# A change to a kernel

A Trainium2 kernel in raw Bass. Each change is traced through the code before it is run; then its result is given, and at the end why.

## The inputs

From the reference program:

~~~python
D_MODEL = 1024
BATCH = 1
SEQ = 512
DEPTH = 1
CHUNK = 64
Q_BLOCK = 128
ROPE_THETA = 500000.0
EPS = 1e-6
NEG = -1e30
MLA_HEADS = 8
MLA_Q_LORA = 384
MLA_KV_LORA = 256
MLA_NOPE = 64
MLA_ROPE = 32
MLA_V = 64
DSA_HEADS = 8
DSA_HEAD_DIM = 64
DSA_ROT = DSA_HEAD_DIM // 4
IDX_HEADS = 8
IDX_DIM = 64
IDX_ROT = IDX_DIM // 4
DSA_TOPK_MAX = 256
N_GROUPS = 8
EXPERTS_PER_GROUP = 4
N_EXPERTS = N_GROUPS * EXPERTS_PER_GROUP
EXPERT_FF = 256
TOPK_IN_GROUP = 2
IN_SIZES = (
    MLA_Q_LORA,
    MLA_KV_LORA,
    MLA_ROPE,
    DSA_HEADS * DSA_HEAD_DIM,
    DSA_HEADS * DSA_HEAD_DIM,
    DSA_HEADS * DSA_HEAD_DIM,
    IDX_HEADS * IDX_DIM,
    IDX_DIM,
    IDX_HEADS,
    D_MODEL,
    D_MODEL,
)
IN_WIDTH = sum(IN_SIZES)
N_META = 16
CONV_WIDTH = D_MODEL
CONV_KERNEL = 31
RWKV_HEAD = 64
RWKV_HEADS = D_MODEL // RWKV_HEAD
RWKV_WIDTH = RWKV_HEADS * RWKV_HEAD
DECAY_LORA = 64
ICLR_LORA = 64
GATE_LORA = 160
D_FF = 2816
FFN_KERNEL = 3
ALPHA = (2.0 * DEPTH) ** 0.25
def setup_inputs(seed=0):
    out = dict(first_inputs(seed))
    for name, value in second_inputs(seed + 1).items():
        if name != "x":
            out[name + "_2"] = value
    return out
def setup_inputs(seed=0):
    import zlib
    import numpy as np
    out = dict(_drawn_inputs(seed))
    spreads = {}
    factors = {'mla_q_norm_g': 2.944, 'b_router_group': 2.857, 'b_router_expert': 3.609}
    for name, (base, spread) in spreads.items():
        noise = np.random.default_rng([zlib.crc32(name.encode()), seed]).standard_normal(out[name].shape)
        drawn = base * np.exp(spread * noise) if base else spread * noise
        out[name] = __import__('jax').numpy.asarray(drawn.astype(out[name].dtype))
    for name, factor in factors.items():
        out[name] = (out[name] * factor).astype(out[name].dtype)
    return out
~~~

## The kernel

This version passes the check below. Parts that the changes do not touch are left out, as marked.

~~~python
from contextlib import ExitStack
import numpy as np
import concourse.bass as bass
from concourse import mybir
F32 = mybir.dt.float32
F32R = mybir.dt.float32r
ALU = mybir.AluOpType
ACT = mybir.ActivationFunctionType
AX = mybir.AxisListType.X
P = 128
D = 1024
KD = D // P
T1 = 512
META = 16
T2 = T1 + META
T3 = T1 + 4
O3 = T2 - T3
RING = 4
# ... lines 19 to 22 left out
HEADS = 8
NOPE, ROPE_D = 64, 32
HD = 64
# ... lines 26 to 33 left out
CH = 64
SLAB_COUNTS = [
# ... lines 36 to 51 left out
PARAM_COLS = [
    ("norm_mix_g", 8), ("mla_q_norm_g", 3), ("mla_kv_norm_g", 2), ("norm_ffn_g", 8), ("final_norm_g", 8),
# ... lines 54 to 60 stand in the diff
    PCOL[_name] = _n
    _n += _c
N_PARAMS = _n
CONST0 = [("ident", P), ("mean1024", P), ("ones64", P), ("mean64", P), ("eps", 4)]
# ... lines 65 to 77 left out
EPS_RMS, EPS_LN, EPS_GN = 0, 1, 2
# ... lines 79 to 95 left out
        half = rot // 2
# ... lines 97 to 116 left out
    c2 = np.zeros((P, N2), f)
# ... lines 118 to 129 left out
    full = np.zeros((kt * P, nt, P), w.dtype)
# ... lines 131 to 142 left out
def lay_out(a):
# ... lines 144 to 176 left out
    slabs = np.concatenate([s[name] for name, _ in SLAB_COUNTS])
# ... lines 178 to 183 left out
    cols = {n: col(a[n]) for n in ("norm_mix_g", "mla_q_norm_g", "mla_kv_norm_g", "norm_ffn_g", "final_norm_g")}
    for n in ("ln_in_g", "ln_in_b", "b_gate", "conv_dw_b", "conv_ln_g", "conv_ln_b", "w0", "a0", "k_k", "k_a",
              "r_k", "lnx_g", "lnx_b", "ln1_g", "ln1_b", "ln2_g", "ln2_b"):
        cols[n] = col(a[n + "_2"])
    cols["mu"] = col(mu)
    cols["conv_dw"] = a["conv_dw_2"][0].reshape(TAPS, 8, P).transpose(2, 1, 0).reshape(P, -1)
# ... lines 190 to 196 stand in the diff
    c0, c1, c2 = shape_constants()
    return {
        "x_t": np.ascontiguousarray(a["x"][0].reshape(T1, 8, P).transpose(2, 1, 0)),
# ... lines 200 to 211 stand in the diff
        first_sems = []
        def sem(name, first=None):
            count[0] += 1
            if first is None:
                return top.enter_context(nc.semaphore(name))
            first_sems.append(nc.alloc_semaphore(name=name))
            return first_sems[-1]
        def sbt(ctx, name, shape, dt=F32):
            return ctx.enter_context(nc.sbuf_tensor(name, shape, dt))
        def block():
            return nc.Block(no_gpsimd_drain=True)
# ... lines 223 to 226 left out
        moe_d = nc.dram_tensor("moe_rows", [T1 + P, D], F32, kind="Internal").ap()
        acc = [top.enter_context(nc.psum_tensor(f"acc{j}", [P, 2, 512], F32)) for j in range(4)]
        ring = [sbt(top, f"ring{j}", [P, 1024]) for j in range(RING)]
        par = sbt(top, "par", [P, N_PARAMS])
# ... lines 231 to 234 left out
        def link(e, eng, ins):
            c = chains[e]
            c[1] += 1
            ins.then_inc(c[0], 1)
            eng.wait_ge(c[0], c[1])
        def k0(name, n=P, at=0):
            return c0[:, C0[name] + at:C0[name] + at + n]
        def pcol(name, k, rows=P):
            return par[0:rows, PCOL[name] + k:PCOL[name] + k + 1]
        def A(j, t, rows=P, r0=0):
            n = len(halves(t))
            return acc[j][r0:r0 + rows, 0:n, 0:t // n]
# ... lines 247 to 252 left out
        def load_slabs(sp, name=None):
# ... lines 254 to 267 left out
        hi_made, lo_made = sem("slab_hi_made"), sem("slab_lo_made")
        x_hi, x_lo, x_count = sem("x_hi_made"), sem("x_lo_made"), [0]
        x_scaled, x_full, fin_count = sem("x_scaled"), sem("x_full"), [0]
        split_rank = {}
# ... lines 272 to 275 left out
        def slab_range(*names):
            table = dict(SLAB_COUNTS)
            return [SLAB0[m] + i for m in names for i in range(table[m])]
        class Weights:
# ... lines 280 to 288 left out
            def act(self, act, n):
# ... lines 290 to 295 left out
                if n - self.depth >= self.first:
                    act.wait_ge(*freed_by[n - self.depth])
                nc.scalar.activation(self.hi[n % self.depth][:, :], ring[n % RING][:, :], ACT.Copy).then_inc(hi_made, 1)
            def pool(self, pool, n):
                if self.next_low is not None and n < self.next_low:
                    return
# ... lines 302 to 307 stand in the diff
                self.act(act, n)
# ... lines 309 to 317 left out
            def all_pool(self, pool, names):
                for n in slab_range(*names):
                    self.pool(pool, n)
                pool.wait_ge(lo_made, split_rank[n] + 1)
            def wait(self, pe, n):
                pe.wait_ge(lo_made, split_rank[n] + 1)
                return self.hi[n % self.depth], self.lo[n % self.depth]
        class Operand:
# ... lines 326 to 329 left out
            def start(self, x, finish=None):
                self.x, self.base, self.finish = x, x_count[0], finish
                x_count[0] += self.kt
                if finish:
                    self.fin = fin_count[0]
                    fin_count[0] += self.kt
            def act(self, act, first=0, end=None):
                for k in range(first, end or self.kt):
# ... lines 338 to 340 left out
                    scaling, func, gain, bias = self.finish
# ... lines 342 to 348 left out
            def low(self, dve, k):
                dve.wait_ge(x_hi, self.base + k + 1)
                if self.finish:
                    dve.wait_ge(x_full, self.fin + k + 1)
                nc.vector.tensor_tensor(self.lo[:, k, :], self.x(k), self.hi[:, k, :].bitcast(F32),
                                        ALU.subtract).then_inc(x_lo, 1)
# ... lines 355 to 420 left out
        def normalize(tag, src, dst, kt, t, mean, gain, bias=None, eps=EPS_RMS, func=None, sent=None, left=None, enter=None, split=None):
# ... lines 422 to 427 left out
            with ExitStack() as ctx:
# ... lines 429 to 431 left out
                with block() as b:
                    if enter:
                        @b.sync
                        def _(sp):
                            enter[0](sp)
# ... lines 437 to 454 left out
                        def _(pool):
                            for n in split[0].ahead(split[1]):
                                split[0].pool(pool, n)
                    @b.scalar
                    def _(act):
# ... lines 460 to 472 left out
                        nc.scalar.activation(fold(std[:, :], t), A(1, t), ACT.Sqrt,
                                             bias=k0("eps", 1, eps)).then_inc(rooted, 1)
                        if centre and not left:
                            for k in range(kt):
                                wait(act, scaled, k + 1)
                                ins = nc.scalar.activation(dst(k), dst(k), func or ACT.Identity, scale=gain(k),
                                                           bias=bias(k))
# ... lines 480 to 482 left out
                    def _(dve):
# ... lines 484 to 492 left out
                        elif centre:
                            wait(dve, centred, kt)
                            wait(dve, squared, kt)
                            for k in range(kt):
                                nc.vector.tensor_tensor(dst(k), dst(k), rstd[:, :], ALU.mult).then_inc(scaled, 1)
                        else:
                            for k in range(kt):
                                nc.vector.scalar_tensor_tensor(out=dst(k), in0=src(k), scalar=gain(k),
                                                               in1=rstd[:, :], op0=ALU.mult, op1=ALU.mult)
                    if sent:
                        @b.sync
                        def _(sp):
                            done, stored, to = sent
                            for k in range(kt):
# ... lines 507 to 515 stand in the diff
                    return c1[:, C1[name] + at:C1[name] + at + n]
                h = sbt(c1x, "h", [P, KD, T1])
                c0_here = sem("c0_here", True)
                x_here = [sem(f"x_here{k}", True) for k in range(KD)]
                def load(sp):
                    sp.dma_start(c0[:, :], const0).then_inc(c0_here, 16)
                    for k in range(KD):
                        sp.dma_start(xt[:, k, :], x_t[:, k, :]).then_inc(x_here[k], 16)
                    sp.dma_start(par[:, :], params_d).then_inc(loaded, 16)
                    load_slabs(sp)
                    sp.dma_start(c1[:, :], const1).then_inc(c1_here, 16)
                    sp.wait_ge(loaded, 16)
# ... lines 528 to 532 left out
                with ExitStack() as mix:
                    mix_rstd = sbt(mix, "mix_rstd", [P, T1])
                    normalize("mix", lambda k: xt[:, k, :], lambda k: h[:, k, :], KD, T1, k0("mean1024"),
                              None, left=mix_rstd, enter=(load, arrived))
# ... lines 537 to 609 stand in the diff
            vb = sbt(att, "vb", [P, 4, 512])
            wi = sbt(att, "wi", [P, 4, HEADS])
# ... lines 612 to 616 left out
            def rotated(dve, swapped, sined, cosed, roped, i, x, kind, prod):
# ... lines 618 to 620 left out
                nc.vector.tensor_tensor(prod[i % 2][0:rows, :], prod[i % 2][0:rows, :],
                                        k1("sin96" if kind else "sin64", T1)[0:rows, :], ALU.mult).then_inc(sined, 1)
                nc.vector.tensor_tensor(x, x, k1("cos96" if kind else "cos64", T1)[0:rows, :], ALU.mult).then_inc(cosed, 1)
                dve.wait_ge(sined, i + 1)
                dve.wait_ge(cosed, i + 1)
                nc.vector.tensor_tensor(x, x, prod[i % 2][0:rows, :], ALU.add).then_inc(roped, 1)
# ... lines 627 to 631 left out
            with ExitStack() as px:
                hx = Operand(px, "in", KD, T1)
# ... lines 634 to 729 left out
                    def _(pool):
                        w.all_pool(pool, in_names + ["v_b"])
                    @b.sync
                    def _(sp):
                        load_slabs(sp, "v_b")
# ... lines 735 to 800 left out
                    def _(pool):
                        w.all_pool(pool, g_names)
                    @b.sync
                    def _(sp):
                        load_slabs(sp, "g_b")
# ... lines 806 to 836 left out
                def _(dve):
                    for i in range(8):
                        dve.wait_ge(up_out, i + 1)
                        rotated(dve, swapped, sined, cosed, roped, i, qa[0:96, i, :], 1, prod)
                @b.gpsimd
                def _(pool):
                    for hd in range(HEADS):
                        link("pool", pool, nc.gpsimd.tensor_copy(ka[64:96, hd, :], kr[64:96, :]))
                @b.sync
                def _(sp):
                    load_slabs(sp, "w_uv")
# ... lines 848 to 862 left out
                def _(pe):
                    pe_tiles(pe, w, "w_o_a", 4, KD, ax, T1, oy_ready, oy_out)
                    pe_tiles(pe, w, "w_o_b", 4, KD, bx, T1, oy_ready, oy_out, first=8)
                @b.scalar
                def _(act):
                    w.begin(act, ["w_o_a"], ax, bx)
                    w.all_act(act, ["w_o_a", "w_o_b"])
                    for n in w.ahead("w_out"):
                        w.act(act, n)
# ... lines 872 to 888 left out
                def _(pool):
                    w.all_pool(pool, ["w_o_a", "w_o_b"])
                    for n in w.ahead("w_out"):
                        w.pool(pool, n)
                @b.sync
                def _(sp):
                    load_slabs(sp, "w_o_b")
# ... lines 896 to 910 left out
                        nc.tensor.matmul(acc[1][64:96, 1, :], k0("mean1024", 32), sq[k % 4][:, :], start=(k == 0),
                                         stop=(k == KD - 1)).then_inc(tallied, 1)
# ... lines 913 to 929 left out
                def _(dve):
                    yx.dve(dve)
                    for i in range(8):
                        dve.wait_ge(xo_ready, i + 1)
                        nc.vector.tensor_tensor(xt[:, i, :], xt[:, i, :], acc[i % 4][:, 0, :],
                                                ALU.add).then_inc(xo_out, 1)
                @b.gpsimd
                def _(pool):
                    w.all_pool(pool, ["w_out"])
                @b.sync
                def _(sp):
                    load_slabs(sp, "w_out")
        attend_sems = [sem("att_" + n, True) for n in ("s_ready", "s_out", "probs", "scaled", "pt_ready", "pt_out", "o_ready", "o_out")]
        def attend(kinds, w):
            s_ready, s_out, probs, scaled, pt_ready, pt_out, o_ready, o_out = attend_sems
            pairs = [(kind, qt, i) for kind in kinds for qt in range(4) for i in range(HEADS // 2)]
            NP = len(pairs)
            two = range(2)
            with ExitStack() as ax, block() as b:
# ... lines 949 to 1004 left out
                    def normal(p):
                        for h_ in two:
                            dve.wait_ge(probs, 2 * p + h_ + 1)
                            link("dve", dve, nc.vector.reciprocal(one(ri, p, h_), one(rs, p, h_)))
                            nc.vector.tensor_scalar(scr(p, h_), scr(p, h_), one(ri, p, h_), None, ALU.mult).then_inc(scaled, 1)
# ... lines 1010 to 1015 left out
                def _(act):
                    def exps(p):
                        scale = pairs[p][0][4]
                        for h_ in two:
                            act.wait_ge(s_out, 2 * p + h_ + 1)
                            link("act", act, nc.scalar.activation(one(nm, p, h_), one(mx, p, h_), ACT.Copy, scale=-scale))
                            nc.scalar.activation(scr(p, h_), scr(p, h_), ACT.Exp, bias=one(nm, p, h_),
                                                 scale=scale, accum_out=one(rs, p, h_)).then_inc(probs, 1)
# ... lines 1024 to 1029 left out
                    def store(p):
                        o, qt, i = pairs[p][0][5], pairs[p][1], pairs[p][2]
                        for h_ in two:
                            act.wait_ge(o_ready, 2 * p + 2)
                            nc.scalar.activation(o[64 * h_:64 * h_ + 64, i, qt * P:(qt + 1) * P], obank(p, h_),
                                                 ACT.Copy).then_inc(o_out, 1)
# ... lines 1036 to 1046 left out
                    act.wait_ge(o_out, 2 * NP)
                @b.gpsimd
# ... lines 1049 to 1058 stand in the diff
                df, e1 = sbt(rx, "rt_df", [P, 4, 8]), sbt(rx, "rt_e1", [P, 4, 8])
# ... lines 1060 to 1065 left out
                rstd, dummy = sbt(rx, "rt_rstd", [P, 4]), sbt(rx, "rt_dummy", [P, 2])
                cleared, lgt_made, lg_turned = sem("rt_cleared", True), sem("rt_lgt_made", True), sem("rt_lg_turned", True)
                rooted, inverted = sem("rt_rooted", True), sem("rt_inverted", True)
# ... lines 1069 to 1072 left out
                def _(sp):
                    sp.dma_start(rb[:, :], router_bias.to_broadcast([P, 40])).then_inc(biased, 16)
                    for t in range(4):
                        sp.wait_ge(parted, 2 * t + 2)
                        sp.dma_start(tok_d[t * P:(t + 1) * P, :], h_tok[:, t, :]).then_inc(kept, 16)
                    sp.dma_start(tok_d[T1:T1 + P, :], h_tok[:, 3, :]).then_inc(kept, 16)
                    sp.wait_ge(kept, 80)
                @b.gpsimd
                def _(pool):
                    nc.gpsimd.memset(lgt[:, :], 0.0).then_inc(cleared, 1)
                    pool.wait_ge(cleared, 1)
                @b.tensor
                def _(pe):
                    pe.wait_ge(lgt_made, 2)
                    for tok in range(4):
                        mm = nc.tensor.transpose(by_token[:, tok, :], lgt[:, tok * P:(tok + 1) * P], k0("ident")[0:96, 0:96])
                    mm.then_inc(lg_turned, 1)
                    for i in range(8):
                        if i >= 4:
                            pe.wait_ge(parted, i - 3)
                        tok, half = i // 2, i % 2
                        for q in range(4):
                            mm = nc.tensor.transpose(acc[i % 4][:, 0, q * P:(q + 1) * P],
                                                     h[:, 4 * half + q, tok * P:(tok + 1) * P], k0("ident"))
                        mm.then_inc(turned, 1)
                    pe.wait_ge(hot_made, 1)
                    for tok in range(4):
                        for t in range(tok + 1):
                            nc.tensor.matmul(acc[3][:, 1, 8 * tok:8 * tok + 8], k1("before" if t == tok else "ones"),
                                             hot[:, t, :], start=(t == 0), stop=(t == tok))
# ... lines 1103 to 1108 stand in the diff
                    L = lambda ins: link("dve", dve, ins)
                    dve.wait_ge(cleared, 1)
                    v.tensor_copy(lgt[64:96, :], acc[1][64:96, 1, :]).then_inc(lgt_made, 1)
                    dve.wait_ge(rooted, 1)
                    v.reciprocal(rstd[:, :], rstd[:, :]).then_inc(inverted, 1)
# ... lines 1114 to 1120 left out
                    def first_best(x, top, n, rev, tmp, best, signal=None):
# ... lines 1122 to 1125 left out
                        ins = v.tensor_tensor(best, tmp, bc(9, n), ALU.is_equal)
# ... lines 1127 to 1169 left out
                def _(act):
                    act.wait_ge(cleared, 1)
                    nc.scalar.activation(lgt[0:40, :], acc[0][0:40, 1, :], ACT.Copy).then_inc(lgt_made, 1)
                    nc.scalar.activation(dummy[:, 0:1], k0("eps", 1, EPS_RMS), ACT.Sqrt)
                    act.wait_ge(lg_turned, 1)
                    nc.scalar.activation(rstd[:, :], by_token[:, :, 64], ACT.Sqrt, bias=k0("eps", 1, EPS_RMS)).then_inc(rooted, 1)
                    nc.scalar.activation(dummy[:, 1:2], k0("eps", 1, EPS_RMS), ACT.Exp)
                    act.wait_ge(inverted, 1)
                    for i in range(8):
# ... lines 1179 to 1193 stand in the diff
            slab_here = [sem(f"moe_in{j}", True) for j in range(RAW)]
            w_hi, w_lo, w_used = sem("moe_w_hi", True), [sem("moe_w_lo_even", True), sem("moe_w_lo_odd", True)], sem("moe_w_used", True)
            onehot, listed, index_made, index_kept = sem("onehot_made", True), sem("slots_listed", True), sem("index_made", True), sem("index_kept", True)
            unused_found, fetched, x_turned, put_back = sem("unused_found", True), sem("rows_fetched", True), sem("rows_turned", True), sem("rows_back", True)
# ... lines 1198 to 1203 left out
            with ExitStack() as ex, block() as b:
# ... lines 1205 to 1256 left out
                            mm = nc.tensor.transpose(bank(5 + k // 4)[:, k % 4 * P:k % 4 * P + P], rows[:, k * P:(k + 1) * P], k0("ident"))
# ... lines 1258 to 1279 left out
                                mm = nc.tensor.transpose(bank(4)[:, f * P:(f + 1) * P], hid[e % 2][:, f * P:(f + 1) * P], k0("ident"))
# ... lines 1281 to 1437 left out
                def _(pool):
# ... lines 1439 to 1442 left out
                    def body(n, g):
# ... lines 1444 to 1446 left out
                        pool.wait_ge(x_turned, n * 2 + 2)
# ... lines 1448 to 1451 left out
                        nc.gpsimd.indirect_dma_start(moe_d, bass.IndirectOffsetOnAxis(ap=index_y[:, 0:1], axis=0), ys[:, :], None).then_inc(put_back, 16)
                        pool.wait_ge(put_back, n * 16 + 16)
                        pool.sem_inc(y_free, 1)
# ... lines 1455 to 1485 stand in the diff
            with ExitStack() as rx:
                mixers(rx, pool_of_h, h, k2, wa)
            ffn(h, r_at)
        def mixers(rx, pool_of_h, h, k2, wa):
# ... lines 1490 to 1495 left out
            wx = ExitStack()
            with ExitStack() as cx:
# ... lines 1498 to 1500 left out
                glu_ready, glu_sig, glu_out = sem("glu_ready"), sem("glu_sig"), sem("glu_out")
# ... lines 1502 to 1517 stand in the diff
                                return
# ... lines 1519 to 1521 left out
                            nc.scalar.activation(fold(sg[i % 2][:, :], T2), A(2 * i % 4 + 1, T2),
                                                 ACT.Sigmoid).then_inc(glu_sig, 1)
# ... lines 1524 to 1530 stand in the diff
                            nc.vector.tensor_tensor(fold(cp[:, i, TAPS - 1:], T2), fold(sg[i % 2][:, :], T2),
                                                    A(2 * i % 4, T2), ALU.mult).then_inc(glu_out, 2)
                    @b.gpsimd
                    def _(pool):
                        w.all_pool(pool, ["conv_in"])
                    @b.sync
                    def _(sp):
                        load_slabs(sp, "conv_in")
                y1 = lambda q: cp[:, q, 0:T2]
# ... lines 1540 to 1544 left out
                N_MIX = len(rw_dest)
                SLOTS = 2
                csum = lambda q: A(2 + q % 2, T2)
                with ExitStack() as tx, block() as b:
# ... lines 1549 to 1552 left out
                    def _(pe):
                        i = 0
                        for name, n in rw_names:
                            pe_tiles(pe, w, name, KD, n, hx, T2, rw_ready, rw_out, first=i, slots=SLOTS)
                            i += n
                    @b.scalar
                    def _(act):
                        act.wait_ge(zeroed, 4)
                        def take(i):
                            act.wait_ge(rw_ready, i + 1)
                            if i >= N_MIX:
                                act.wait_ge(conv_done, i - N_MIX + 1)
                                act.wait_ge(rw_out, i)
                                nc.scalar.activation(fold(y1(i - N_MIX), T2), A(i % SLOTS, T2), ACT.Sigmoid,
                                                     bias=pcol("b_gate", i - N_MIX)).then_inc(rw_out, 1)
# ... lines 1568 to 1574 left out
                    def _(pool):
                        nc.gpsimd.tensor_scalar(keep[:, :], par[:, o_mu:o_mu + 27], -1.0, 1.0, ALU.mult,
                                                ALU.add).then_inc(zeroed, 1)
                        for i in range(3):
                            nc.gpsimd.memset(sh[i][:, 0:1], 0.0).then_inc(zeroed, 1)
                        w.all_pool(pool, [name for name, n in rw_names])
# ... lines 1581 to 1667 left out
                    def over(j, mat, x, rows=P, start=True, stop=True):
                        for s, (lo, hi) in enumerate(halves(T2)):
                            mm = nc.tensor.matmul(acc[j][0:rows, s, 0:hi - lo], mat, x[:, lo:hi], start=start, stop=stop)
                        return mm
# ... lines 1672 to 1798 left out
                    nc.gpsimd.tensor_copy(own[:, :, :], k0("ident")[0:16, 0:16].unsqueeze(2).to_broadcast([16, 16, 64])).then_inc(owned, 1)
# ... lines 1800 to 1825 left out
        def recurrence(r, k, v, kk, a, o, wc, k2, kk_r):
# ... lines 1827 to 1831 left out
            DIAG = 16
# ... lines 1833 to 1836 left out
            X_, M_, MT_, BACK = 0, 2, 4, 6
            pe_did, act_did, dve_did, pool_did = sem("rec_pe"), sem("rec_act"), sem("rec_dve"), sem("rec_pool")
            TM_A, TM_B, TM_K, TM_V = range(4)
# ... lines 1840 to 1930 left out
            with ExitStack() as nx, block() as b:
# ... lines 1932 to 1935 left out
                X = unit("X")
# ... lines 1937 to 1955 left out
                JOINT = (X_, BACK)
                OUT = (BACK + 1, BACK)
                KEYED = (X_, M_)
# ... lines 1959 to 2481 left out
                    def over(j, mat, x, rows=P, start=True, stop=True):
                        for s, (lo, hi) in enumerate(halves(T3)):
                            mm = nc.tensor.matmul(acc[j][0:rows, s, 0:hi - lo], mat, x[:, lo:hi], start=start, stop=stop)
                        return mm
# ... lines 2486 to 2569 left out
                    nc.gpsimd.tensor_copy(own[:, :, :], k0("ident")[0:16, 0:16].unsqueeze(2).to_broadcast([16, 16, 64])).then_inc(owned, 1)
# ... lines 2571 to 2578 left out
                def _(sp):
                    h_back = sem("gn_h_back")
                    sp.dma_start(h[:, :, :], h_d).then_inc(h_back, 16)
                    load_slabs(sp, "g_up")
                    sp.wait_ge(h_back, 16)
# ... lines 2584 to 2596 left out
                def _(sp):
                    sp.dma_start(y[:, :, :], y_d).then_inc(back, 16)
                    for name in names:
                        load_slabs(sp, name)
                    sp.wait_ge(back, 16)
                @b.tensor
                def _(pe):
                    pe_tiles(pe, w, "gate_b", KD, 8, hx, T3, g_ready, g_out)
                    pe_tiles(pe, w, "rw_out", KD, 8, ox, T3, o_ready, o_out, prior=(g_out, 8))
                    pe_tiles(pe, w, "w_o2", KD, 8, yx, T3, w_ready, w_out, prior=(o_out, 8))
# ... lines 2607 to 2647 left out
        def ffn(h, free_at):
            up_ready, up_read, tapped, silued, hid_made = (sem("ff_" + n) for n in ("up_ready", "up_read", "tapped", "silued", "hid"))
            dn_ready, dn_out, stored = sem("ff_dn_ready"), sem("ff_dn_out"), sem("out_stored")
            with ExitStack() as fx:
# ... lines 2652 to 2666 left out
                    def _(pe):
                        pe_tiles(pe, w, "ffn_up", KD, 2 * NF, hx, T3, up_ready, up_read)
# ... lines 2669 to 2720 left out
                    def _(sp):
                        load_slabs(sp, "ffn_up")
                wux.close()
                with ExitStack() as dx, block() as b:
# ... lines 2725 to 2728 left out
                    def _(pe):
                        pe_tiles(pe, w, "ffn_down", NF, 8, ux, T1, dn_ready, dn_out)
# ... lines 2731 to 2741 left out
                    def _(dve):
                        ux.dve(dve)
                        for i in range(8):
                            dve.wait_ge(dn_ready, i + 1)
                            nc.vector.scalar_tensor_tensor(out=h[:, i, META:], in0=h[:, i, META:], scalar=ALPHA,
                                                           in1=acc[i % 4][:, 0, :], op0=ALU.mult, op1=ALU.add).then_inc(dn_out, 1)
                    @b.gpsimd
                    def _(pool):
                        w.all_pool(pool, ["ffn_down"])
                    @b.sync
                    def _(sp):
                        load_slabs(sp, "ffn_down")
            ht = lambda q: h[:, q, META:]
            normalize("ln2", ht, ht, KD, T1, k0("mean1024"), lambda q: pcol("ln2_g", q), lambda q: pcol("ln2_b", q), EPS_LN,
                      sent=(sem("out_made"), stored, out))
# ... lines 2757 to 2768 stand in the diff
    import concourse.bacc as _bacc
# ... lines 2770 to 2779 left out
~~~

## The check

Each version is built for the chip and then run in the instruction-level simulator with its race detector on. The run must end, and the outputs must be finite and agree with the reference within bounds. A version can fail by a data race, a semaphore race, a deadlock, NaN or inf, wrong values, a read of memory that it has not written, or a refusal by the build. The simulator fills memory that was never written with NaN and refuses most reads of bytes that still belong to an earlier tile.

## Change 1, to the kernel above

~~~diff
--- before.py
+++ after.py
@@ -54,7 +54,7 @@
     ("ln_in_g", 8), ("ln_in_b", 8), ("b_gate", 16), ("conv_dw", 8 * TAPS), ("conv_dw_b", 8),
     ("conv_ln_g", 8), ("conv_ln_b", 8), ("mu", 27), ("w0", 8), ("a0", 8), ("k_k", 8), ("k_a", 8),
     ("r_k", 8), ("lnx_g", 8), ("lnx_b", 8), ("ln1_g", 8), ("ln1_b", 8), ("ffn_dw", 3 * 2 * NF),
-    ("ln2_g", 8), ("ln2_b", 8), ("router", 8 * 40), ("meta", 8 * META),
+    ("ln2_g", 8), ("ln2_b", 8), ("router", 8 * 40),
 ]
 PCOL, _n = {}, 0
 for _name, _c in PARAM_COLS:
@@ -190,7 +190,6 @@
     cols["ffn_dw"] = a["ffn_dw_2"][0].reshape(3, 2 * NF, P).transpose(2, 1, 0).reshape(P, -1)
     r = np.concatenate([a["w_router_group"][0], a["w_router_expert"][0]], 1)
     cols["router"] = r.reshape(8, P, 40).transpose(1, 0, 2).reshape(P, -1)
-    cols["meta"] = a["meta_tokens_2"].reshape(META, 8, P).transpose(2, 1, 0).reshape(P, -1)
     for name, n in PARAM_COLS:
         assert cols[name].shape == (P, n), (name, cols[name].shape)
     params = np.concatenate([cols[name] for name, _ in PARAM_COLS], 1)
@@ -200,12 +199,13 @@
         "slabs": slabs, "moe_slabs": moe, "params": np.ascontiguousarray(params),
         "router_bias": np.concatenate([a["b_router_group"][0], a["b_router_expert"][0]])[None],
         "const0": c0, "const1": c1, "const2": c2,
+        "meta_rows": a["meta_tokens_2"], "final_row": a["final_norm_g"][None],
     }
 def halves(t):
     return [(0, t)] if t <= 512 else [(0, t // 2), (t // 2, t)]
 def fold(ap, t):
     return ap.rearrange("p (h w) -> p h w", h=len(halves(t)))
-def program(nc, x_t, slabs, moe_slabs, params_d, router_bias, const0, const1, const2, out):
+def program(nc, x_t, slabs, moe_slabs, params_d, router_bias, const0, const1, const2, meta_rows, final_row, out):
     top = ExitStack()
     with top:
         count = [0]
@@ -302,6 +302,11 @@
                 self.next_low = n + 1
                 pool.wait_ge(hi_made, split_rank[n] + 1)
                 nc.gpsimd.tensor_tensor(self.lo[n % self.depth][:, :], ring[n % RING][:, :],
+                                        self.hi[n % self.depth][:, :].bitcast(F32), ALU.subtract).then_inc(lo_made, 1)
+            def dve(self, dve, n):
+                self.next_low = n + 1
+                dve.wait_ge(hi_made, split_rank[n] + 1)
+                nc.vector.tensor_tensor(self.lo[n % self.depth][:, :], ring[n % RING][:, :],
                                         self.hi[n % self.depth][:, :].bitcast(F32), ALU.subtract).then_inc(lo_made, 1)
             def begin(self, act, names, *operands):
                 n = slab_range(*names)[0]
@@ -507,9 +512,9 @@
                                 sp.wait_ge(done, k + 1)
                                 sp.dma_start(to[:, k, :], dst(k)).then_inc(stored, 16)
                             sp.wait_ge(stored, 16 * kt)
-        loaded = sem("inputs_loaded")
+        loaded, h_turned = sem("inputs_loaded"), sem("h_turned")
         v_back = sem("v_back")
-        def first_block(xt):
+        def first_block(first, xt):
             with ExitStack() as c1x:
                 c1 = sbt(c1x, "c1", [P, N1])
                 def k1(name, n=P, at=0):
@@ -537,73 +542,109 @@
                     with ExitStack() as att:
                         w_out = attention_part(att, mix, xt, h, k1, mix_rstd, c1_here)
                     out_projection(xt, h, w_out)
+                x1 = first.enter_context(nc.sbuf_tensor("x1_tok", [P, 4, D], F32, side="right"))
                 with ExitStack() as mx:
-                    experts(mx, xt, h, k1)
-        def enter_second(xt, h, c2, root):
-            const2_in = sem("const2_in")
-            scaled, x_sq, x_summed, meaned, centred = (sem("ent_" + n) for n in ("scaled", "x_sq", "x_summed", "meaned", "centred"))
-            y_sq, y_summed, eased, under, rooted = (sem("ent_" + n) for n in ("y_sq", "y_summed", "eased", "under", "rooted"))
+                    experts(mx, xt, x1, h, k1)
+            return x1
+        def enter_second(x1, h, c2, turned):
+            const2_in, meta_in, gain_in = sem("const2_in"), sem("ent_meta_in"), sem("ent_gain_in")
+            came = [sem(f"ent_rows_in{t}") for t in range(4)]
+            added, gained, squared, centred, eased, rooted, normed = (sem("ent_" + n) for n in (
+                "added", "gained", "squared", "centred", "eased", "rooted", "normed"))
+            m_squared, m_centred, m_rooted, m_normed, m_turned, m_out = (sem("ent_meta_" + n) for n in (
+                "squared", "centred", "rooted", "normed", "turned", "out"))
+            bank = lambda i: acc[i // 2][:, i % 2, :]
             with ExitStack() as ex, block() as b:
-                sqx = [sbt(ex, f"ent_sqx{i}", [P, T1]) for i in range(4)]
-                sqy = [sbt(ex, f"ent_sqy{i}", [P, T2]) for i in range(4)]
-                ease = sbt(ex, "ent_ease", [P, T2])
+                x = [sbt(ex, f"ent_x{t}", [P, D]) for t in range(4)]
+                xm, gain = sbt(ex, "ent_meta", [META, D]), sbt(ex, "ent_gain", [P, D])
+                spare, spare_m = [sbt(ex, f"ent_spare{i}", [P, D]) for i in range(2)], sbt(ex, "ent_spare_meta", [META, D])
+                total, minus, sq, var, ease, root = (sbt(ex, "ent_" + n, [P, 4]) for n in ("total", "minus", "sq", "var", "ease", "root"))
+                of_meta, dummy = sbt(ex, "ent_of_meta", [META, 4]), sbt(ex, "ent_dummy", [P, 1])
                 EPS_OF_LN, EPS_OF_RMS = 1e-5, 1e-6
+                one = lambda y, t: y[:, t:t + 1]
                 @b.sync
                 def _(sp):
+                    sp.dma_start(xm[:, :], meta_rows).then_inc(meta_in, 16)
+                    sp.dma_start(gain[:, :], final_row.to_broadcast([P, D])).then_inc(gain_in, 16)
+                    for t in range(4):
+                        sp.dma_start(x[t][:, :], moe_d[t * P:(t + 1) * P, :]).then_inc(came[t], 16)
                     sp.dma_start(c2[:, :], const2).then_inc(const2_in, 16)
+                    for t in range(4):
+                        sp.wait_ge(came[t], 16)
                     sp.wait_ge(const2_in, 16)
                 @b.gpsimd
                 def _(pool):
                     nc.clear_and_free_semaphores(first_sems)
-                    o = PCOL["meta"]
-                    nc.gpsimd.tensor_copy(h[:, :, 0:META], par[:, o:o + 8 * META].rearrange("p (k t) -> p k t", k=8)).then_inc(scaled, 1)
-                    nc.gpsimd.memset(ease[:, 0:META], EPS_OF_LN).then_inc(eased, 1)
                 @b.tensor
                 def _(pe):
-                    def over(j, x, k, t):
-                        for s, (lo, hi) in enumerate(halves(t)):
-                            mm = nc.tensor.matmul(acc[j][:, s, 0:hi - lo], k0("mean1024"), x[:, lo:hi], start=(k == 0), stop=(k == 7))
-                        return mm
+                    pe.wait_ge(m_normed, 1)
                     for k in range(KD):
-                        pe.wait_ge(scaled, k + 2)
-                        mm = over(0, h[:, k, :], k, T2)
-                    mm.then_inc(meaned, 1)
-                    for k in range(KD):
-                        pe.wait_ge(x_sq, k + 1)
-                        over(2, sqx[k % 4], k, T1).then_inc(x_summed, 1)
-                    for k in range(KD):
-                        pe.wait_ge(y_sq, k + 1)
-                        over(1, sqy[k % 4], k, T2).then_inc(y_summed, 1)
+                        mm = nc.tensor.transpose(bank(7)[:, META * k:META * k + META], xm[:, k * P:(k + 1) * P],
+                                                 k0("ident")[0:META, 0:META])
+                    mm.then_inc(m_turned, 1)
+                    for t in range(4):
+                        pe.wait_ge(normed, t + 1)
+                        for k in range(KD):
+                            if t == 0 and k == 7:
+                                pe.wait_ge(m_out, KD)
+                            mm = nc.tensor.transpose(bank(k)[:, t * P:(t + 1) * P], x[t][:, k * P:(k + 1) * P], k0("ident"))
+                            if t == 3:
+                                mm.then_inc(turned, 1)
                 @b.scalar
                 def _(act):
-                    act.wait_ge(scaled, 1)
+                    nc.scalar.activation(dummy[:, :], k0("eps", 1, EPS_RMS), ACT.Sqrt)
+                    act.wait_ge(m_centred, 1)
+                    nc.scalar.activation(spare_m[:, :], xm[:, :], ACT.Square, bias=of_meta[:, 1:2], accum_out=of_meta[:, 2:3]).then_inc(m_squared, 1)
+                    act.wait_ge(m_squared, 1)
+                    nc.scalar.activation(of_meta[:, 3:4], of_meta[:, 2:3], ACT.Sqrt, scale=1.0 / D,
+                                         bias=k0("eps", 1, EPS_LN)[0:META, :]).then_inc(m_rooted, 1)
+                    act.wait_ge(m_turned, 1)
                     for k in range(KD):
-                        nc.scalar.activation(h[:, k, META:T2], xt[:, k, :], ACT.Copy, scale=pcol("final_norm_g", k)).then_inc(scaled, 1)
-                    for k in range(4):
-                        nc.scalar.activation(sqx[k][:, :], xt[:, k, :], ACT.Square).then_inc(x_sq, 1)
-                    for k in range(KD):
-                        act.wait_ge(centred, k + 1)
-                        if k >= 4:
-                            act.wait_ge(y_summed, k - 3)
-                        nc.scalar.activation(sqy[k % 4][:, :], h[:, k, :], ACT.Square).then_inc(y_sq, 1)
-                        if k < 4:
-                            act.wait_ge(x_summed, k + 1)
-                            nc.scalar.activation(sqx[k][:, :], xt[:, k + 4, :], ACT.Square).then_inc(x_sq, 1)
-                    act.wait_ge(under, 1)
-                    nc.scalar.activation(root[:, :], root[:, :], ACT.Sqrt).then_inc(rooted, 1)
+                        nc.scalar.activation(h[:, k, 0:META], bank(7)[:, META * k:META * k + META], ACT.Identity,
+                                             scale=pcol("ln_in_g", k), bias=pcol("ln_in_b", k)).then_inc(m_out, 1)
+                    def rooted_variance(t):
+                        act.wait_ge(eased, t + 1)
+                        act.wait_ge(centred, t + 1)
+                        nc.scalar.activation(one(root, t), one(var, t), ACT.Sqrt, scale=1.0 / D, bias=one(ease, t)).then_inc(rooted, 1)
+                    for t in range(4):
+                        act.wait_ge(added, t + 1)
+                        if t:
+                            act.wait_ge(squared, t)
+                        nc.scalar.activation(spare[0][:, :], x[t][:, :], ACT.Square, accum_out=one(sq, t)).then_inc(squared, 1)
+                        if t:
+                            rooted_variance(t - 1)
+                        act.wait_ge(gained, t + 1)
+                        nc.scalar.activation(spare[1][:, :], x[t][:, :], ACT.Square, bias=one(minus, t), accum_out=one(var, t)).then_inc(centred, 1)
+                    rooted_variance(3)
                 @b.vector
                 def _(dve):
-                    tt = nc.vector.tensor_tensor
-                    dve.wait_ge(meaned, 1)
-                    for k in range(KD):
-                        tt(fold(h[:, k, :], T2), fold(h[:, k, :], T2), A(0, T2), ALU.subtract).then_inc(centred, 1)
-                    dve.wait_ge(x_summed, 8)
-                    nc.vector.tensor_scalar(ease[:, META:T2], acc[2][:, 0, :], EPS_OF_RMS, EPS_OF_LN, ALU.add, ALU.mult).then_inc(eased, 1)
-                    dve.wait_ge(eased, 2)
-                    dve.wait_ge(y_summed, 8)
-                    tt(fold(root[:, :], T2), A(1, T2), fold(ease[:, :], T2), ALU.add).then_inc(under, 1)
-                    dve.wait_ge(rooted, 1)
-                    link("dve", dve, nc.vector.reciprocal(root[:, :], root[:, :]))
+                    v = nc.vector
+                    L = lambda ins: link("dve", dve, ins)
+                    dve.wait_ge(meta_in, 16)
+                    L(v.tensor_reduce(of_meta[:, 0:1], xm[:, :], AX, ALU.add))
+                    v.tensor_scalar(of_meta[:, 1:2], of_meta[:, 0:1], -1.0 / D, None, ALU.mult).then_inc(m_centred, 1)
+                    dve.wait_ge(m_rooted, 1)
+                    L(v.reciprocal(of_meta[:, 3:4], of_meta[:, 3:4]))
+                    dve.wait_ge(m_centred, 1)
+                    v.tensor_scalar(xm[:, :], xm[:, :], of_meta[:, 1:2], of_meta[:, 3:4], ALU.add, ALU.mult).then_inc(m_normed, 1)
+                    dve.wait_ge(gain_in, 16)
+                    def scaled(t):
+                        dve.wait_ge(came[t], 16)
+                        v.tensor_tensor(x[t][:, :], x[t][:, :], x1[:, t, :], ALU.add).then_inc(added, 1)
+                        dve.wait_ge(squared, t + 1)
+                        L(v.tensor_tensor_reduce(x[t][:, :], x[t][:, :], gain[:, :], 1.0, 0.0, ALU.mult, ALU.add, one(total, t)))
+                        v.tensor_scalar(one(minus, t), one(total, t), -1.0 / D, None, ALU.mult).then_inc(gained, 1)
+                        v.tensor_scalar(one(ease, t), one(sq, t), EPS_OF_LN / D, EPS_OF_LN * EPS_OF_RMS, ALU.mult, ALU.add).then_inc(eased, 1)
+                    def normal(t):
+                        dve.wait_ge(rooted, t + 1)
+                        L(v.reciprocal(one(root, t), one(root, t)))
+                        dve.wait_ge(gained, t + 1)
+                        v.tensor_scalar(x[t][:, :], x[t][:, :], one(minus, t), one(root, t), ALU.add, ALU.mult).then_inc(normed, 1)
+                    for t in range(4):
+                        scaled(t)
+                        if t:
+                            normal(t - 1)
+                    normal(3)
         def attention_part(att, mix, xt, h, k1, mix_rstd, c1_here):
             qb, kb = sbt(att, "qb", [P, 4, T1]), sbt(att, "kb", [P, 4, T1])
             qi, ki = sbt(att, "qi", [P, 4, T1]), sbt(att, "ki", [P, T1])
@@ -1049,10 +1090,11 @@
                 def _(pool):
                     for n in w.ahead("w_o_a"):
                         w.pool(pool, n)
-        def route(h, k1, h_tok, comb, rank, passes):
+        def route(xt, x1, h, k1, h_tok, comb, rank, passes):
             biased, hot_made, ranked = sem("rt_biased", True), sem("rt_hot", True), sem("rt_ranked", True)
             shifted, exped, paired, exped2 = sem("rt_shifted", True), sem("rt_exped", True), sem("rt_paired", True), sem("rt_exped2", True)
             turned, parted, kept = sem("rt_turned", True), sem("rt_parted", True), sem("rt_rows_kept", True)
+            x_turned, x_parted = sem("rt_x_turned", True), sem("rt_x_parted", True)
             with ExitStack() as rx, block() as b:
                 rb = sbt(rx, "rt_bias", [P, 40])
                 lg = sbt(rx, "rt_lg", [P, 4, 40])
@@ -1103,6 +1145,16 @@
                     for t in range(4):
                         mm = nc.tensor.matmul(acc[3][:, 1, 32:40], k1("ones"), hot[:, t, :], start=(t == 0), stop=(t == 3))
                     mm.then_inc(ranked, 1)
+                    for i in range(8):
+                        if i < 4:
+                            pe.wait_ge(parted, i + 5)
+                        else:
+                            pe.wait_ge(x_parted, i - 3)
+                        tok, half = i // 2, i % 2
+                        for q in range(4):
+                            mm = nc.tensor.transpose(acc[i % 4][:, 0, q * P:(q + 1) * P],
+                                                     xt[:, 4 * half + q, tok * P:(tok + 1) * P], k0("ident"))
+                        mm.then_inc(x_turned, 1)
                 @b.vector
                 def _(dve):
                     v = nc.vector
@@ -1179,15 +1231,20 @@
                         act.wait_ge(turned, i + 1)
                         nc.scalar.activation(h_tok[:, i // 2, i % 2 * 512:i % 2 * 512 + 512], acc[i % 4][:, 0, :],
                                              ACT.Copy, scale=rstd[:, i // 2:i // 2 + 1]).then_inc(parted, 1)
+                    def x_rows(i):
+                        act.wait_ge(x_turned, i + 1)
+                        nc.scalar.activation(x1[:, i // 2, i % 2 * 512:i % 2 * 512 + 512], acc[i % 4][:, 0, :], ACT.Copy).then_inc(x_parted, 1)
                     act.wait_ge(shifted, 1)
                     nc.scalar.activation(e1[:, :, :], df[:, :, :], ACT.Exp).then_inc(exped, 1)
                     act.wait_ge(paired, 1)
                     nc.scalar.activation(small[:, 5, :], small[:, 3, :], ACT.Exp).then_inc(exped2, 1)
-        def experts(mx, xt, h, k1):
+                    for i in range(8):
+                        x_rows(i)
+        def experts(mx, xt, x1, h, k1):
             comb, rank = sbt(mx, "comb", [P, 4, GROUPS + 1, 5]), sbt(mx, "rank", [P, 4, GROUPS + 2])
             passes = mx.enter_context(nc.sbuf_tensor("passes", [P, 1], mybir.dt.int32))
             with ExitStack() as tx:
-                route(h, k1, sbt(tx, "h_tok", [P, 4, D]), comb, rank, passes)
+                route(xt, x1, h, k1, sbt(tx, "h_tok", [P, 4, D]), comb, rank, passes)
             PER = len(MOE_ORDER)
             AHEAD, RAW = MOE_AHEAD, MOE_RAW
             number = {key: u for u, key in enumerate(MOE_ORDER)}
@@ -1455,31 +1512,6 @@
                     pool.sem_inc(y_free, 1)
                     fetch(0)
                     groups(pool, body)
-            m_turned, m_added = sem("moe_turned", True), sem("moe_added", True)
-            with ExitStack() as ex, block() as b:
-                mt = [sbt(ex, f"moe_tok{t}", [P, D]) for t in range(4)]
-                came = [sem(f"moe_rows_in{t}", True) for t in range(4)]
-                @b.sync
-                def _(sp):
-                    for t in range(4):
-                        sp.dma_start(mt[t][:, :], moe_d[t * P:(t + 1) * P, :]).then_inc(came[t], 16)
-                    for t in range(4):
-                        sp.wait_ge(came[t], 16)
-                @b.tensor
-                def _(pe):
-                    for t in range(4):
-                        pe.wait_ge(came[t], 16)
-                    for k in range(KD):
-                        if k >= 4:
-                            pe.wait_ge(m_added, k - 3)
-                        for t in range(4):
-                            mm = nc.tensor.transpose(bank(k % 4)[:, t * P:(t + 1) * P], mt[t][:, k * P:(k + 1) * P], k0("ident"))
-                        mm.then_inc(m_turned, 1)
-                @b.vector
-                def _(dve):
-                    for k in range(KD):
-                        dve.wait_ge(m_turned, k + 1)
-                        nc.vector.tensor_tensor(xt[:, k, :], xt[:, k, :], bank(k % 4), ALU.add).then_inc(m_added, 1)
         def second_block(pool_of_h, r_at, h, c2, wa):
             def k2(name, n=CH, at=0):
                 return c2[:, C2[name] + at:C2[name] + at + n]
@@ -1502,16 +1534,32 @@
                 px = cx.enter_context(ExitStack())
                 hx = Operand(px, "h", KD, T2)
                 w = Weights(px, "h", 3)
-                hx.start(lambda q: h[:, q, :], (lambda q: nc.vector.tensor_tensor(h[:, q, :], h[:, q, :], wa[:, :], ALU.mult),
-                                                ACT.Identity, lambda q: pcol("ln_in_g", q), lambda q: pcol("ln_in_b", q)))
+                hx.start(lambda q: h[:, q, :])
+                from_turned = lambda q: acc[q // 2][:, q % 2, :]
+                first_slabs = slab_range("conv_in")[:2]
+                meta_hi, full_made = sem("h_meta_hi"), [sem("h_full_even"), sem("h_full_odd")]
                 with ExitStack() as gx, block() as b:
                     sg = [sbt(gx, f"glu_sg{i}", [P, T2]) for i in range(2)]
                     @b.tensor
                     def _(pe):
+                        pe.wait_ge(x_lo, hx.base + 2)
                         pe_tiles(pe, w, "conv_in", KD, 16, hx, T2, glu_ready, glu_out)
                     @b.scalar
                     def _(act):
-                        w.begin(act, ["conv_in"], hx)
+                        def round_turned(q):
+                            act.wait_ge(h_turned, q + 1)
+                            nc.scalar.activation(hx.hi[:, q, META:], from_turned(q), ACT.Identity, scale=pcol("ln_in_g", q),
+                                                 bias=pcol("ln_in_b", q)).then_inc(x_hi, 1)
+                            if q % 2:
+                                nc.scalar.activation(h[:, q, META:], from_turned(q), ACT.Identity, scale=pcol("ln_in_g", q),
+                                                     bias=pcol("ln_in_b", q)).then_inc(full_made[1], 1)
+                        w.act(act, first_slabs[0])
+                        nc.scalar.activation(hx.hi[:, :, 0:META], h[:, :, 0:META], ACT.Copy).then_inc(meta_hi, 1)
+                        for q in range(4):
+                            round_turned(q)
+                        w.act(act, first_slabs[1])
+                        for q in range(4, KD):
+                            round_turned(q)
                         def take(t):
                             i = t // 2
                             if t % 2 == 0:
@@ -1524,7 +1572,19 @@
                         tile_loop(act, w, [("conv_in", KD, 16)], take)
                     @b.vector
                     def _(dve):
-                        hx.dve(dve)
+                        def full(q):
+                            dve.wait_ge(h_turned, q + 1)
+                            nc.vector.tensor_scalar(h[:, q, META:], from_turned(q), pcol("ln_in_g", q), pcol("ln_in_b", q),
+                                                    ALU.mult, ALU.add).then_inc(full_made[0], 1)
+                        w.dve(dve, first_slabs[0])
+                        dve.wait_ge(meta_hi, 1)
+                        for q in range(KD):
+                            if q % 2 == 0:
+                                full(q)
+                            if q == 4:
+                                w.dve(dve, first_slabs[1])
+                            dve.wait_ge(full_made[q % 2], q // 2 + 1)
+                            hx.low(dve, q)
                         nc.vector.memset(cp[:, :, 0:TAPS - 1], 0.0)
                         for i in range(8):
                             dve.wait_ge(glu_sig, i + 1)
@@ -2757,12 +2817,12 @@
         with ExitStack() as second:
             with ExitStack() as first:
                 xt = first.enter_context(nc.sbuf_tensor("xt", [P, KD, T1], F32, side="right"))
-                first_block(xt)
+                x1 = first_block(first, xt)
                 x2r_at = -(-nc.sbuf_base // 32) * 32
                 x2r, c2 = sbt(second, "x2r", [P, 2, KD, T2]), sbt(second, "c2", [P, N2])
                 x2 = x2r[:, 0, :, :]
                 wa = sbt(second, "wa", [P, T2])
-                enter_second(xt, x2, c2, wa)
+                enter_second(x1, x2, c2, h_turned)
             second_block(x2r, x2r_at + 4 * KD * T2, x2, c2, wa)
 def kernel(**inputs):
     import numpy as _np
~~~

### Trace

1. Hunks in order.
   - The `meta` columns leave `par`. `meta_rows` and `final_row` become inputs, and the `program` arguments are extended in the same order as the dictionary.
   - `Weights.dve` is added. It writes `lo` and increments `lo_made` from VectorE.
   - `h_turned` is new. `x1_tok` [P,4,1024] (16 KiB) is allocated on the right side.
   - `enter_second` is rewritten in row layout: `x[t]`, `xm`, `gain`, statistics, banks 0 to 7, and 20 semaphores.
   - `route` adds eight trips of four transposes of `xt` into `acc[i%4][:,0,:]` and copies into `x1`.
   - The last block of `experts` goes.
   - The conv_in block reads the turned rows straight from PSUM. `wa` is no longer used for `hx`.

2. Does `route` overwrite a bank still being read? The first pass ends with `parted` = 8. New trip i=0 waits `parted >= 5`, which is the reader of old trip 4 on `acc[0]`. Trip 3 waits 8. Trip 4 waits `x_parted >= 1`, the reader of new trip 0, and trip 7 waits 4. Each wait names the last reader of its bank. The one-hot products go to `acc[3][:,1,:]`, another bank.

3. Can that order deadlock? ScalarE drains all eight `parted`, then waits `shifted` and `paired`, then `x_turned`. TensorE waits `hot_made` from VectorE, issues `ranked`, and then the new transposes. None of the printed waits on VectorE's path needs `x_parted`. Its left-out lines cannot need a name that did not exist before. No cycle shows.

4. Layout of `x1`: trip i=5 has tok 2, half 1, and q=3 is feature block 7. It lands in columns 384:512 of the half, so column 512+384 = 896 = 7*128. `moe_d` rows have the same order, because the removed code took `k * P` columns for block k. The sum `x + x1` is therefore aligned. `x1` is written by `x_rows` and first read two blocks later.

5. Arithmetic. With u = x*g and ms = sum(x^2)/D, the RMS norm followed by layer norm is (u - mean u)/sqrt(var u + 1e-5*(ms + 1e-6)).
   - `ease` = sq*(1e-5/D) + 1e-11, and `sq` is taken before the gain because the VectorE multiply waits `squared >= t+1`.
   - `var` is the sum of (u+minus)^2, scaled by 1/D in the Sqrt.
   - Metadata rows use the layer-norm epsilon only, as the removed `ease[:,0:META]` did.
   The values match.

6. Orders in `enter_second`, t=0. `added`=1, then Square makes `squared`=1. The multiply is linked, `minus` makes `gained`=1, `ease` makes `eased`=1, and ScalarE makes `centred`=1.
   - At t=1 ScalarE waits `added >= 2` and `squared >= 1` before reusing `spare[0]`, then roots t=0 after `eased >= 1` and `centred >= 1`. That also covers `spare[1]`.
   - VectorE runs scaled(1), whose `squared >= 2` comes before the root in ScalarE's order, and then normal(0) on `rooted >= 1`.
   - At the end ScalarE's `rooted_variance(3)` meets `normal(3)` on `rooted >= 4`.
   The loop advances, and every in-place write of `x[t]` follows its readers.

7. Meta path. `xm` is reduced, ScalarE squares it, `m_rooted` follows, and VectorE overwrites `xm` only after that. TensorE turns it into bank 7, columns 0:128. Trip t=0, k=7 waits `m_out >= 8`, so ScalarE has left bank 7. Transposes into other column ranges of a bank do not accumulate. At t=3 `h_turned` rises to 8, in matmul order.

8. Does the conv_in block start overwriting banks 0 and 1 early? TensorE waits `x_lo >= base+2`. `low(1)` follows `x_hi >= base+2`, `full(0)` and `full_made[1] >= 1`, so all four reads of banks 0 and 1 are done. Banks 2 to 7 belong to later tiles. Tile 0 contracts over KD=8, whose last operand needs `low(7)` and hence every read.

9. Is `h` complete before `low`? Metadata columns of `h` came from the previous block, and their high part is behind `meta_hi >= 1`. Even q waits `full_made[0]`, odd q waits `full_made[1]`. Each semaphore has one incrementing engine: q=6 waits 4 and q=7 waits 4. The high and full values may differ by a rounding, and the subtraction absorbs that.

10. Do ScalarE and VectorE meet in one bank? After `meta_hi`, ScalarE reads bank 0 for `hx.hi` while `full(0)` reads bank 0. Both waits are `h_turned >= 1`. Nothing orders the two reads. The Trainium skill's PSUM page says read against read in one bank and quadrant collides on silicon. Both only read, so no bytes conflict. A detector that also counts bank occupancy by readers would report it, which leaves a real risk.

11. `lo_made` now has two incrementing engines. VectorE makes low parts for slabs first+0 and first+1. `next_low` is then first+2 when the GpSimd body is traced, so no slab is done twice. GpSimd's first slab waits only `hi_made` for first+2. Could it count before VectorE's second? That depends on whether `tile_loop` issues `w.act(first+2)` before or after `take(1)`. If after, `glu_ready` needs `x_lo` = base+8, which lies behind VectorE's second slab. If before, no wait orders the two increments. `tile_loop` is left out, so the printed lines do not decide it.

12. Operands: `tensor_tensor_reduce` and `tensor_scalar` take SBUF operands, or one PSUM tensor with per-partition scalars. GpSimd touches no PSUM. `final_row.to_broadcast` repeats a source only, which a DMA may do. The left-out lines prevent a full space or semaphore total.

13. Weighing: arithmetic, bank reuse by TensorE and all in-place orders close. The riskiest new accesses are the paired reads of bank q, which conflict in no byte, and the shared `lo_made`, whose order rests on the unseen loop. The TensorE overwrite of banks 0 and 1 is closed by `pe.wait_ge(x_lo, hx.base + 2)`. The forecast is a narrow pass, with a semaphore race or bank conflict as the alternatives.

Verdict before the run: it passes the check (chance of passing: 54 in 100).

### Result

The version failed with a data race.

~~~text
PsumBankConflict: PSUM bank conflict (core 0): DVE READ(acc0) and the earlier Activation READ(acc0) both use PSUM bank 0, partitions 0-31, and nothing orders them: the earlier instruction is Activation instruction #804 and engine DVE is only synchronized with Activation instructions through #803.
Prior Instruction I-7345 : ACT Activation wait:S[h_turned]>=1 out=[dt.float32r@h_xhi_set+16:[[4224, 128], [1, 512]]] in=[dt.float32@acc0_set:[[1024, 128], [1, 512]], dt.float32@par_set+37:[[900, 128], [1, 1]], dt.float32@par_set+29:[[900, 128], [1, 1]], 0] func=ActivationFunctionType.Identity  update:S[x_hi_made]++1
Current Instruction I-7435 : DVE TensorScalarPtr wait:S[h_turned]>=1 out=[dt.float32@x2r_set+16:[[8448, 128], [1, 512]]] in=[dt.float32@acc0_set:[[1024, 128], [1, 512]], dt.float32@par_set+29:[[900, 128], [1, 1]], dt.float32@par_set+37:[[900, 128], [1, 1]]] op0=AluOpType.mult reverse0=False op1=AluOpType.add reverse1=False apply_transpose=False is_tensor_scalar_addr=False is_scalar_tensor_tensor=False is_tensor_tensor_scan=False negate_second_output=False  update:S[h_full_even]++1
~~~

## Trying a fix

Step 10 found this: Activation #804 (I-7345, `round_turned(0)`) and DVE I-7435 (`full(0)`) read bank 0 with only `h_turned >= 1`. Even banks need ScalarE first, which `x_hi` signals. Step 11's undecided `lo_made` order likely needs GpSimd held behind VectorE's second increment.

~~~diff
--- before.py
+++ after.py
@@ -1575,4 +1575,5 @@
                         def full(q):
                             dve.wait_ge(h_turned, q + 1)
+                            dve.wait_ge(x_hi, hx.base + q + 1)
                             nc.vector.tensor_scalar(h[:, q, META:], from_turned(q), pcol("ln_in_g", q), pcol("ln_in_b", q),
                                                     ALU.mult, ALU.add).then_inc(full_made[0], 1)
@@ -1593,4 +1594,5 @@
                     @b.gpsimd
                     def _(pool):
+                        pool.wait_ge(lo_made, split_rank[first_slabs[1]] + 1)
                         w.all_pool(pool, ["conv_in"])
                     @b.sync
~~~

ScalarE reads each even bank once, before its `x_hi` increment, so `full` at q = 0, 2, 4 and 6 follows that read; odd banks have only ScalarE readers. ScalarE waits for nothing from these VectorE steps before round 7, so no cycle shows. GpSimd now counts `lo_made` only after both VectorE increments. No semaphore or space is added. Left-out loops and later code, which the stopped run never reached, remain the main risk. Chance of passing: 82 in 100.

The patched version passed the check.

The run confirms that the patched version passes in the simulator; it was not run on a chip. The `x_hi` wait cures the reader pair: VectorE's read of an even bank now follows ScalarE's. The `h_turned` wait kept before it is redundant, since `x_hi` follows that count. The `lo_made` wait rests on a guess at the left-out `tile_loop`, and no run tested that hunk alone; if the guess is wrong, it only adds order.

## Why change 1 failed

The deciding rule is in the Trainium skill's PSUM page: two different engines on one bank and 32-partition quadrant collide even when both only read. The page gives status 1004 and mostly wrong data for colliding reads, so on a chip the results could be wrong whenever the two reads overlap. Before the change this operand was read from `h` in SBUF, so no such pair existed.

The trace in hindsight. Step 10 found the exact pair and cited the right rule, then reduced it to a possible risk with "Both only read, so no bytes conflict". Step 13 repeated that as "conflict in no byte" and forecast a pass. The untested assumption was that the detector reports only overlapping bytes with a write, although step 10 itself named one that counts bank occupancy by readers. The two identical `h_turned` waits, with `meta_hi` raised before ScalarE's first bank read, already left the pair unordered.

Step 11's separate suspicion, two engines incrementing `lo_made` with no printed order between them, was neither confirmed nor refuted, since the first run stopped at the bank conflict. An increment that a wait did not count is safe when ordered after that wait or after the increments it counted. The patched version supplies the second: GpSimd waits for VectorE's second slab before its own first increment. Steps 2, 8 and 9 hold as the deciding steps on bank reuse and on `h`.

To carry over. When a change lets two engines access one PSUM bank and quadrant, even if both only read and whichever columns they touch, look for a wait or a chain of waits that orders one access after the other. A shared wait on the TensorE producer orders each reader after the write but not the readers against each other.
